# A change to a kernel

A Trainium2 kernel in Tile. Each change is traced through the code before it is run; then its result is given, and at the end why.

## The inputs

From the reference program:

~~~python
D_MODEL = 1024
BATCH = 1
SEQ = 1024
DEPTH = 1
HEAD_DIM = 64
N_ATTN_HEADS = 16
D_ATTN = N_ATTN_HEADS * HEAD_DIM
N_RWKV_HEADS = D_MODEL // HEAD_DIM
D_RWKV = N_RWKV_HEADS * HEAD_DIM
ROPE_DIM = HEAD_DIM // 4
ROPE_THETA = 500000.0
DILATED_GROUPS = ((128, 1), (512, 4), (2048, 16))
BLOCK = 128
DECAY_LORA = 64
ICLR_LORA = 64
GATE_LORA = 128
D_FF = -(-8 * D_MODEL // (3 * 256)) * 256
RMS_EPS = 1e-6
GN_EPS = 64e-5
N_BRANCHES = 2
D_SHIFTED = 3 * D_RWKV + DECAY_LORA + ICLR_LORA + GATE_LORA
D_IN_PROJ = 3 * D_ATTN + D_SHIFTED + N_BRANCHES * D_MODEL
kernel_name = "hybrid_dilated_attn_rwkv7_block"
_drawn_inputs = setup_inputs
def setup_inputs(seed: int = 0) -> dict:
    key = jax.random.key(seed)
    ks = jax.random.split(key, 22)
    f32 = jnp.float32
    L = DEPTH
    def nrm(k, shape, scale):
        return jax.random.normal(k, shape, f32) * scale
    return {
        "x": nrm(ks[0], (BATCH, SEQ, D_MODEL), 1.0),
        "norm_mix_g": 1.0 + nrm(ks[1], (L, D_MODEL), 0.02),
        "w_in": nrm(ks[2], (L, D_MODEL, D_IN_PROJ), D_MODEL ** -0.5),
        "shift_mu": jax.random.uniform(ks[3], (L, D_SHIFTED), f32),
        "decay_w0": jax.random.uniform(ks[4], (L, D_RWKV), f32, -6.0, 1.0),
        "decay_w2": nrm(ks[5], (L, DECAY_LORA, D_RWKV), 0.1 * DECAY_LORA ** -0.5),
        "iclr_a0": nrm(ks[6], (L, D_RWKV), 0.1),
        "iclr_a2": nrm(ks[7], (L, ICLR_LORA, D_RWKV), 0.1 * ICLR_LORA ** -0.5),
        "gate_g2": nrm(ks[8], (L, GATE_LORA, D_RWKV), GATE_LORA ** -0.5),
        "k_k": 0.85 + nrm(ks[9], (L, D_RWKV), 0.02),
        "k_a": 1.0 + nrm(ks[10], (L, D_RWKV), 0.02),
        "r_k": nrm(ks[11], (L, N_RWKV_HEADS, HEAD_DIM), 0.1),
        "ln_x_w": 1.0 + nrm(ks[12], (L, D_RWKV), 0.02),
        "ln_x_b": nrm(ks[13], (L, D_RWKV), 0.02),
        "proj_attn": nrm(ks[14], (L, D_ATTN, D_MODEL), D_ATTN ** -0.5),
        "proj_rwkv": nrm(ks[15], (L, D_RWKV, D_MODEL), D_RWKV ** -0.5),
        "w_out": nrm(ks[16], (L, D_MODEL, D_MODEL), D_MODEL ** -0.5),
        "norm_ffn_g": 1.0 + nrm(ks[17], (L, D_MODEL), 0.02),
        "ffn_w_gate": nrm(ks[18], (L, D_MODEL, D_FF), D_MODEL ** -0.5),
        "ffn_w_up": nrm(ks[19], (L, D_MODEL, D_FF), D_MODEL ** -0.5),
        "ffn_w_down": nrm(ks[20], (L, D_FF, D_MODEL), D_FF ** -0.5),
        "norm_final_g": 1.0 + nrm(ks[21], (D_MODEL,), 0.02),
    }
def setup_inputs(seed=0):
    import zlib
    import numpy as np
    out = dict(_drawn_inputs(seed))
    spreads = {}
    factors = {'norm_mix_g': 4.18,
     'decay_w2': 64.0,
     'iclr_a0': 4.132,
     'iclr_a2': 4.331,
     'k_k': 200.0,
     'k_a': 8.0,
     'ln_x_w': 200.0,
     'ln_x_b': 200.0,
     'norm_ffn_g': 31.512,
     'norm_final_g': 20.729}
    for name, (base, spread) in spreads.items():
        noise = np.random.default_rng([zlib.crc32(name.encode()), seed]).standard_normal(out[name].shape)
        drawn = base * np.exp(spread * noise) if base else spread * noise
        out[name] = __import__('jax').numpy.asarray(drawn.astype(out[name].dtype))
    for name, factor in factors.items():
        out[name] = (out[name] * factor).astype(out[name].dtype)
    return out
~~~

## The kernel

This version passes the check below. Parts that the changes do not touch are left out, as marked.

~~~python
from contextlib import ExitStack, nullcontext
import numpy as np
import concourse.bass as bass
import concourse.tile as tile
from concourse import mybir
from concourse.masks import make_identity
F32 = mybir.dt.float32
F32R = mybir.dt.float32r
BF16 = mybir.dt.bfloat16
AF = mybir.ActivationFunctionType
ALU = mybir.AluOpType
PSUM = bass.MemoryType.PSUM
P = 128
S = 1024
DM = 1024
KT = DM // P
NH = 16
HD = 64
NPAIR = NH // 2
HALF = 512
NF = 2816 // P
L = 64
NCH = HALF // L
UP = 4
UW = HALF // UP
NC = NCH // UP
NQ = S // UW
NEG = -1.0e30
UNITS = ((0, 0), (1, 0), (0, 1), (1, 1))
LAG = 2
SOFT = 24 + 4 * LAG + 16
EG = 1.0
S0 = 0.3
S1 = 0.7
SE = 0.6
PB = (4, 4)
GATES = ((), {6: (0, 1), 7: (2, 3), 8: (4,), 9: (5, 6), 10: (7,), 11: (8, 9), 12: (10,), 13: (11, 12), 14: (13, 14), 15: (15,)}, {})
DECAY = float(np.exp(np.float64(-0.5)))
C_K, C_V, C_SH, C_LORA, C_GLO, C_GA, C_GB = 1024, 2048, 3072, 6144, 6272, 6400, 7424
def host_constants():
    half = 8
    inv = np.float32(500000.0) ** (-np.arange(half, dtype=np.float32) * np.float32(2.0 / 16))
    ang = np.arange(S, dtype=np.float32)[:, None] * inv.astype(np.float32)[None, :]
    cos, sin = np.cos(ang).astype(np.float32).T, np.sin(ang).astype(np.float32).T
    rc = np.ones((P, S), np.float32)
    rs = np.zeros((P, S), np.float32)
    for h in range(2):
# ... lines 48 to 51 left out
        rs[o + 8 : o + 16] = sin
    d = 7 * P + np.arange(P)[:, None] - np.arange(S)[None, :]
    m = ((d >= 0) & (d <= 128)).astype(np.int64)
    m += (d >= 0) & (d <= 512) & (d % 4 == 0)
    m += (d >= 0) & (d % 16 == 0)
    nbias = np.where(m > 0, -np.log(np.maximum(m, 1)), -NEG).astype(np.float32)
    s = np.arange(L)[:, None]
    t = np.arange(L)[None, :]
    gm = np.concatenate([(s < t), (s <= t)], axis=1).astype(np.float32)
    gm = np.tile(gm, (2, 1))
    bones = np.kron(np.eye(2, dtype=np.float32), np.ones((HD, HD), np.float32))
    i16 = np.arange(L)
    om = ((i16[:, None] // 32 == i16[None, :] // 32) & (i16[:, None] % 32 < 16) & (i16[None, :] % 32 >= 16))
    reset = (np.arange(HALF) % L != 0).astype(np.float32)[None].repeat(P, 0)
    return {
        "c_rope": np.concatenate([rc, rs], axis=1),
# ... lines 68 to 70 left out
        "c_off16": np.tile(om.astype(np.float32), (2, 1)),
# ... lines 72 to 74 left out
VECS = [
# ... lines 76 to 80 left out
NV = 98
def by_pair(t):
    return t.rearrange("p (x t) -> p x t", x=UP)
def chain_of(gens):
    for g in gens:
        yield from g
def mixed(*jobs):
    live = [[g, (e - s) / n, s + 0.5 * (e - s) / n] for g, n, s, e in jobs]
    while live:
        j = min(live, key=lambda j: j[2])
        j[2] += j[1]
        try:
            next(j[0])
        except StopIteration:
            live.remove(j)
            continue
        yield j[0]
def run(*jobs, first_only=False):
    n = jobs[0][1]
    for g in mixed(*jobs):
        if g is jobs[0][0]:
            n -= 1
            if first_only and n == 0:
                return
class K:
    def __init__(self, ctx, tc, a):
        self.ctx, self.tc, self.nc, self.a = ctx, tc, tc.nc, a
        pool = lambda n, b, **k: ctx.enter_context(tc.tile_pool(name=n, bufs=b, **k))
        self.const = pool("const", 1)
        self.wp = pool("wp", 2)
        self.dram = pool("dram", 1, space=bass.MemoryType.DRAM)
        self.hp = pool("h", 1)
        self.psg_ctx = ExitStack()
        self.psg = self.psg_ctx.enter_context(tc.tile_pool(name="psg", bufs=2, space=PSUM, reuse_waits="tile"))
    def setup(self, n0):
        nc, a = self.nc, self.a
        self.xt = [n0.tile([P, DM], F32, tag="xt", name=f"xt{i}", bufs=8) for i in range(8)]
        for i in range(4):
            nc.sync.dma_start(self.xt[i], a["x"][0, i * P : (i + 1) * P, :])
        self.ident = self.const.tile([P, P], F32, name="ident")
        make_identity(nc, self.ident)
        self.eps = self.const.tile([P, 2], F32, name="eps")
        nc.vector.memset(self.eps[:, 0:1], 1e-6)
        nc.vector.memset(self.eps[:, 1:2], 64e-5)
        self.vec = self.const.tile([P, NV], F32, name="vec")
        self.omu = self.const.tile([P, 26], F32, name="omu")
        self.oka = self.const.tile([P, 8], F32, name="oka")
        nc.scalar.preload_act_table_set("sqrt_and_others")
        for names, eng in ((VECS[:1], nc.sync), (VECS[1:], nc.gpsimd)):
            rows = self.wp.tile([P, P], F32, tag="wraw", name=f"rows{len(names)}", bufs=3)
# ... lines 131 to 135 left out
            pt = self.psg.tile([P, HALF], F32, tag="g", name=f"pvec{len(names)}")
# ... lines 137 to 146 left out
    def v(self, name, i):
        o = V0[name] + i
        return self.vec[:, o : o + 1]
    def rstd(self, pool, src, name):
        nc = self.nc
        junk = pool.tile([P, DM], F32, tag="nj", name=f"nj_{name}", bufs=1)
        st = pool.tile([P, 2], F32, tag="nst", name=f"nst_{name}", bufs=4)
        nc.scalar.activation(junk, src, AF.Square, accum_out=st[:, 0:1])
        nc.scalar.activation(st[:, 0:1], st[:, 0:1], AF.Sqrt, bias=self.eps[:, 0:1], scale=1.0 / DM)
        nc.vector.reciprocal(out=st[:, 1:2], in_=st[:, 0:1])
        return st[:, 1:2]
    def act(self, name, half):
        return [self.hp.tile([P, KT, HALF], F32R, tag=f"{x}{half}", name=f"{name}{x}{half}") for x in ("hi", "lo")]
    def to_features(self, xs, dst, half, gname, psum):
        nc = self.nc
        hi, lo = dst
        for f in range(KT):
            pt = psum.tile([P, HALF], F32, tag="tr", name=f"trf_{gname}_{half}_{f}")
            for j in range(4):
                nc.tensor.transpose(pt[:, j * P : (j + 1) * P], xs[j][:, f * P : (f + 1) * P], self.ident)
            g = self.v(gname, f)
            nc.scalar.activation(hi[:, f, :], pt, AF.Copy, scale=g)
            nc.vector.scalar_tensor_tensor(out=lo[:, f, :], in0=pt, scalar=g, in1=hi[:, f, :],
                                           op0=ALU.mult, op1=ALU.subtract)
    def weights(self, src, name, lo_eng=None, pools=None, home=None):
# ... lines 172 to 175 left out
        for i in range(2):
            raw = self.wp.tile([P, n, P], F32, tag="wraw", name=f"wr_{name}_{i}", bufs=3)
            nc.sync.dma_start(raw, src[:, i * n : (i + 1) * n, :])
            whi, wlo = home[i] if home else (pl.tile([P, n, P], F32R, tag=tag, name=f"w{x}_{name}_{i}", bufs=b)
# ... lines 180 to 183 left out
        return out
    def gemm(self, w, act, half, name, psum=None):
        g = self.gemm_steps(w, act, half, name, psum)
        while True:
            try:
                next(g)
            except StopIteration as e:
                return e.value
    def gemm_steps(self, w, act, half, name, psum=None):
        nc = self.nc
        hi, lo = act[half]
        pg = (psum or self.psg).tile([P, HALF], F32, tag="g", name=f"pg_{name}_{half}")
# ... lines 196 to 204 left out
    def gemm_both(self, w, act, name, psum):
        nc = self.nc
        pgs = [psum.tile([P, HALF], F32, tag="g", name=f"pg_{name}_{u}") for u in range(2)]
        n = 3 * KT
        i = 0
        for k, (whi, wlo) in enumerate(w):
            for lw, x in ((whi, 0), (whi, 1), (wlo, 0)):
                for u in range(2):
                    nc.tensor.matmul(pgs[u], lw, act[u][x][:, k, :], start=(i == 0), stop=(i == n - 1),
                                     skip_group_check=True)
                i += 1
        return pgs
    def first_norm(self):
        nc, tc = self.nc, self.tc
        self.h = []
        with tc.tile_pool(name="n0", bufs=1) as pool, tc.tile_pool(name="n0p", bufs=3, space=PSUM) as ps:
            self.setup(pool)
            for half in range(2):
                xs = []
                for j in range(4):
                    i = half * 4 + j
                    xt = self.xt[i]
                    r = self.rstd(pool, xt, f"x{i}")
                    nc.vector.tensor_scalar(out=xt, in0=xt, scalar1=r, scalar2=None, op0=ALU.mult)
                    xs.append(xt)
                self.h.append(self.act("h", half))
                self.to_features(xs, self.h[half], half, "norm_mix_g", ps)
    def attention(self, oa, fill, ob, pb):
        nc, tc, a = self.nc, self.tc, self.a
        with ExitStack() as ctx:
            pool = lambda n, b, **k: ctx.enter_context(tc.tile_pool(name=n, bufs=b, reuse_waits="tile", **k))
            cp, self.sb = pool("ac", 1), pool("asb", 2)
            self.ps = pool("aps", 2, space=PSUM)
            self.rope = cp.tile([P, 2, S], F32, name="rope")
            nc.sync.dma_start(self.rope, a["c_rope"].rearrange("p (i s) -> p i s", i=2))
            self.nbias = cp.tile([P, S], F32, name="nbias")
            nc.sync.dma_start(self.nbias, a["c_bias"])
            self.qsw = [cp.tile([P, HALF], F32, name=f"qsw{i}") for i in range(2)]
# ... lines 243 to 246 left out
            run((self.attn_scores(0, *UNITS[0]), 4, 0.0, 1.0),
                (chain_of(self.gate_gemm(m) for m in fill.get(-1, ())), 9, 0.0, 1.0))
            for pr in range(NPAIR):
                if pr + 1 < NPAIR:
                    ms = fill.get(pr, ())
                    run((self.attn_soft(pr, oa), SOFT, 0.0, 1.0), (self.attn_gemm(pr + 1), 27, 0.0, EG),
                        (chain_of(self.gate_gemm(m) for m in ms), 9 * len(ms) + 1, EG, 1.0))
                else:
                    rest = chain_of([self.gate_gemm(m) for m in fill.get(pr, ())] + [self.proj_rwkv(ob, pb)])
                    run((self.attn_soft(pr, oa), SOFT, 0.0, 0.4), (rest, 80, 0.0, 1.0), first_only=True)
        return rest
    def attn_gemm(self, pr):
# ... lines 259 to 262 left out
        def put():
            if late:
                u, t = late.pop()
                pt = ps.tile([P, HALF], F32, tag="pt", name=f"ptv{pr}_{u}", bufs=2)
                for j in range(4):
                    nc.tensor.transpose(pt[:, j * P : (j + 1) * P], t[:, j * P : (j + 1) * P], self.ident)
                pv = pt.rearrange("p (j x d) -> p j x d", j=4, x=2)
                dst = vt[:, 4 * u : 4 * u + 4]
                nc.scalar.copy(dst[:, :, :, 0:HD], pv)
                nc.vector.tensor_tensor(out=dst[:, :, :, HD:P], in0=pv, in1=dst[:, :, :, 0:HD], op=ALU.subtract)
        vt = self.vt[pr] = sb.tile([P, 8, 2, P], F32R, tag="vt", name=f"vt{pr}", bufs=2)
        w = self.weights(w_in[:, C_V + pr * P : C_V + (pr + 1) * P], f"v{pr}", nc.gpsimd)
        for u in range(2):
            pg = yield from self.later(self.gemm_steps(w, h, u, f"v{pr}"), put)
            t = sb.tile([P, HALF], F32, tag="qk", name=f"vv{pr}_{u}", bufs=2)
# ... lines 278 to 281 left out
    def later(self, g, f):
        for n in range(100):
            if n == 2:
                f()
            try:
                next(g)
            except StopIteration as e:
                return e.value
            yield
    def attn_qk(self, pr, kind, off):
# ... lines 292 to 294 left out
        for u in range(2):
# ... lines 296 to 298 left out
            t = sb.tile([P, HALF], F32, tag="qk", name=f"qk_{nm}", bufs=2)
# ... lines 300 to 306 left out
            tmp = sb.tile([P, HALF], F32, tag="rt", name=f"rt_{nm}", bufs=2)
# ... lines 308 to 310 left out
            for hh in range(2):
                A, B = hh * HD, (1 - hh) * HD
                st = sb.tile([P, HALF], F32R, tag=f"st{kind}{hh}", name=f"st_{nm}_{hh}",
# ... lines 314 to 318 left out
                if kind == "q":
                    s2 = sb.tile([P, HALF], F32R, tag=f"sx{hh}", name=f"sx_{nm}_{hh}", bufs=3)
# ... lines 321 to 325 left out
    def attn_scores(self, pr, g, hh):
# ... lines 327 to 329 left out
        for j in range(4):
# ... lines 331 to 334 left out
            pb = sb.tile([P, (g + 1) * HALF], F32, tag=f"pb{g}", name=f"pb{nm}_{j}", bufs=PB[g])
            mn = sb.tile([P, 4], F32, tag="mn", name=f"mn{nm}_{j}", bufs=6)
            last = None
            for b in range(g + 1):
                n = min(HALF, nk - b * HALF)
                sc = ps.tile([P, HALF], F32, tag="sc", name=f"sc{nm}_{j}_{b}", bufs=3)
# ... lines 341 to 344 left out
                nc.vector.tensor_tensor_reduce(
                    out=pb[:, b * HALF : b * HALF + n], in0=sc[:, :n], in1=nbias[:, bo : bo + n],
                    scale=1.0, scalar=(3.0e38 if last is None else last), op0=ALU.add, op1=ALU.min,
                    accum_out=mn[:, b : b + 1])
                last = mn[:, b : b + 1]
            nc.scalar.activation(pb[:, :nk], pb[:, :nk], AF.Exp, bias=last, scale=-1.0, accum_out=mn[:, 2:3])
            nc.vector.reciprocal(out=mn[:, 3:4], in_=mn[:, 2:3])
            if j % 2 == 0:
                nc.vector.tensor_scalar(out=pb[:, :nk], in0=pb[:, :nk], scalar1=mn[:, 3:4], scalar2=None, op0=ALU.mult)
            else:
                nc.scalar.activation(pb[:, :nk], pb[:, :nk], AF.Copy, scale=mn[:, 3:4])
            probs.append(pb)
            yield
    def attn_values(self, pr, g, hh, oa):
# ... lines 359 to 361 left out
        if hh == 0:
            self.ob[g] = sb.tile([P, HALF], F32, tag="ob", name=f"ob{pr}_{g}", bufs=2)
        ob = self.ob[g]
        po = ps.tile([P, HALF], F32, tag="po", name=f"po{nm}", bufs=1)
        nkb = 4 * (g + 1)
        parts = []
        for kb in range(nkb + LAG):
            if kb < nkb:
                j0 = max(0, kb - 4 * g)
                c0 = j0 * P
                pt = ps.tile([P, HALF], F32, tag="pt", name=f"pt{nm}_{kb}", bufs=2)
                for j in range(j0, 4):
                    nc.tensor.transpose(pt[:, j * P : (j + 1) * P], probs[j][:, kb * P : (kb + 1) * P], self.ident)
                ph = sb.tile([P, HALF], F32R, tag="ph", name=f"ph{nm}_{kb}", bufs=3)
                pl = sb.tile([P, HALF], F32R, tag="pl", name=f"pl{nm}_{kb}", bufs=3)
# ... lines 377 to 385 left out
        A = hh * HD
# ... lines 387 to 390 left out
    def attn_soft(self, pr, oa):
        for i, (g, hh) in enumerate(UNITS):
# ... lines 393 to 397 left out
            else:
                nxt = None
            jobs = [(self.attn_values(pr, g, hh, oa), nv, 0.0, 1.0)]
            if nxt:
                jobs.append((nxt, 4, s0, e0))
            yield from mixed(*jobs)
    def shifted(self, sb, pg, i, u, prev, tag, nm, bufs):
        nc = self.nc
        tmp = self.wp.tile([P, HALF + 1], F32, tag="sh", name=f"sh_{nm}", bufs=2)
        if u == 0:
            nc.vector.memset(tmp[:, 0:1], 0.0)
        else:
            nc.vector.tensor_copy(tmp[:, 0:1], prev[:, HALF : HALF + 1])
        nc.scalar.activation(tmp[:, 1:], pg, AF.Copy, scale=self.v("shift_mu", i))
        xm = sb.tile([P, HALF], F32, tag=tag, name=f"xm_{nm}", bufs=bufs)
        nc.vector.scalar_tensor_tensor(out=xm, in0=pg, scalar=self.omu[:, i : i + 1], in1=tmp[:, 0:HALF],
                                       op0=ALU.mult, op1=ALU.add)
        return xm, tmp
    def lora(self, sd, ad, gd):
        nc, a, h, sb = self.nc, self.a, self.h, self.rb
        w_in = a["w_in"][0]
        R = (slice(0, HD), slice(HD, P))
        w2, g2 = (sb.tile([P, DM], F32, tag="uv", name=n, bufs=2) for n in ("w2", "g2"))
# ... lines 421 to 423 left out
        whh = sb.tile([P, 2, DM], F32R, tag="g", name="whh", bufs=2)
        wll = sb.tile([P, DM], F32R, tag="bk", name="wll", bufs=1)
        ghi, glo = (sb.tile([P, DM], F32R, tag="bkt", name=n, bufs=2) for n in ("ghi", "glo"))
# ... lines 427 to 433 left out
        for dst, nm, c0, i, tag in ((la, "lora", C_LORA, 24, "rk"), (gl, "glo", C_GLO, 25, "tt")):
            w = self.w_lora if dst is la else self.weights(w_in[:, c0 : c0 + P], nm)
            prev = None
            for u in range(2):
                pg = yield from self.gemm_steps(w, h, u, nm)
                xm, prev = self.shifted(sb, pg, i, u, prev, tag, f"{nm}{u}", 2)
                x2 = sb.tile([P, 2, HALF], F32R, tag=("ar" if dst is la else "uv"), name=f"{nm}x{u}", bufs=2)
# ... lines 441 to 452 left out
        for pr in range(NPAIR):
            ms = slice(pr * P, (pr + 1) * P)
            for u in range(2):
                cs = slice(u * HALF, (u + 1) * HALF)
                x, y = la[u], gl[u]
                for kind, dst, bias, parts in (
                    ("w", sd, "decay_w0", ((whh[:, 0, ms], x[:, 0, :]), (wll[R[0], ms], x[R[0], 0, :]))),
                    ("a", ad, "iclr_a0", ((whh[:, 1, ms], x[:, 1, :]), (wll[R[1], ms], x[R[1], 1, :]))),
                    ("g", gd, None, ((ghi[:, ms], y[:, 0, :]), (ghi[:, ms], y[:, 1, :]), (glo[:, ms], y[:, 0, :]))),
                ):
                    pg = self.rp.tile([P, HALF], F32, tag=("pm", "lv", "pm", "st")[n % 4], name=f"pl{kind}{pr}_{u}",
# ... lines 464 to 466 left out
                    t = sb.tile([P, HALF], F32, tag=("am", "gg", "sy", "sg")[n % 4], name=f"lt{kind}{pr}_{u}", bufs=1)
# ... lines 468 to 474 left out
    def rwkv(self, sd, ad, gd, ob, first, fill):
        nc, tc, a = self.nc, self.tc, self.a
        with ExitStack() as ctx:
            pool = lambda n, b, **k: ctx.enter_context(tc.tile_pool(name=n, bufs=b, reuse_waits="tile", **k))
            self.rc, self.rb = pool("rc", 1), pool("rb", 1)
            self.rp = pool("rp", 1, space=PSUM)
            self.gmask = self.rc.tile([P, P], F32, name="gmask")
            self.bones = self.rc.tile([P, P], F32R, name="bones")
            self.cent = self.rc.tile([P, P], F32, name="cent")
            self.reset = self.rc.tile([P, HALF], BF16, name="reset")
            self.off16 = self.rc.tile([P, L], F32, name="off16")
# ... lines 486 to 492 left out
            self.blk16 = self.rc.tile([P, 4], F32, name="blk16")
            nc.sync.dma_start(self.blk16, a["c_blk16"])
            self.td, self.tdt = (self.rc.tile([P, NCH, L], F32, name=n) for n in ("td", "tdt"))
            self.d2 = [self.dram.tile([2, 2 * NCH * 65 * L], F32, name=f"d2_{i}") for i in range(2)]
            nc.gpsimd.memset(self.td, 0.0)
            zero = self.td.rearrange("p c s -> p (c s)")
            for d in self.d2:
                for i in range(2):
                    flat = d[i].rearrange("(p f) -> p f", p=P)
                    nc.sync.dma_start(flat[:, :HALF], zero)
                    nc.sync.dma_start(flat[:, HALF:], zero[:, : flat.shape[1] - HALF])
            self.xm, self.svs, self.unit, self.feat, self.py, self.rk = {}, {}, {}, {}, {}, {}
            self.xd = {x: self.dram.tile([DM, S], F32, name=f"xd{x}") for x in "rkv"}
            dd = (sd, ad)
            N = 2 * NPAIR
            gates = lambda ms: [self.gate_gemm(m) for m in ms]
            pres, bons, outs, feats = {}, {}, {}, {}
            run((chain_of([self.lora(sd, ad, gd), self.rwkv_gemm([(q, "k") for q in range(UP)])]), 1, 0.0, 1.0))
            with tc.issue_after(self.last_sigmoid.ins):
                pre = nc.scalar.preload_act_table_set("natural_log_exp_and_others")
            with tc.issue_after(pre.ins):
                run((self.rwkv_feat(0, dd, "k"), 4, 0.1, 0.5), (self.rwkv_pre(0), 12, 0.6, 1.0),
                    (self.rwkv_feat(1, dd), 4, 0.7, 0.85), (self.rwkv_bonus(0), 2, 0.85, 1.0),
                    (self.rwkv_gemm([(q, x) for q in range(UP) for x in "rv"]), 18 * UP, 0.0, 0.6),
                    (chain_of(gates(first)), 9 * len(first) + 1, 0.6, 1.0))
            later = [(q, "k") for q in range(UP, NPAIR)] + [(q, x) for q in range(UP, NPAIR) for x in "rv"]
            for n in range(N):
# ... lines 520 to 522 left out
                later = later[k:]
                ms = fill.get(n, ())
                f += gates(ms)
                nf += 9 * len(ms)
                pres[n + 1], bons[n + 1] = self.rwkv_pre(n + 1), self.rwkv_bonus(n + 1)
                feats[n + 2], outs[n] = self.rwkv_feat(n + 2, dd), self.rwkv_out(n, gd, ob)
                own = {"last": pres.get(n), "pre": pres[n + 1] if n + 1 < N else None, "bonus": bons[n + 1] if n + 1 < N else None,
                       "feat": feats[n + 2] if n + 2 < N else None, "out": outs.get(n - 1)}
                run((self.unit_steps(n, own), len(self.ALONG), 0.0, 1.0), (chain_of(f), nf, 0.0, 1.0))
            for _ in outs[N - 1]:
                pass
    ALONG = (("last", "pre", "pre"), ("pre", "pre", "out"), ("out", "pre", "pre"), ("pre", "feat", "pre", "feat"),
             ("feat", "pre", "feat"), ("pre", "bonus", "pre", "bonus"))
    def unit_steps(self, n, own):
        chain = self.rwkv_chain(n)
        for along in self.ALONG:
            next(chain, None)
            for x in along:
                if own[x] is not None:
                    next(own[x], None)
            yield
    def rwkv_gemm(self, tiles):
        nc, a, sb = self.nc, self.a, self.rb
        h = self.h
        for pr, kind in tiles:
            i0 = {"r": 0, "k": 8, "v": 16}[kind]
            c0 = C_SH + (i0 + pr) * P
            w = self.weights(a["w_in"][0][:, c0 : c0 + P], f"s{kind}{pr}", nc.gpsimd)
            prev = None
            for u in range(2):
                pg = yield from self.gemm_steps(w, h, u, f"s{kind}{pr}")
                xm, prev = self.shifted(sb, pg, i0 + pr, u, prev, "xs", f"{kind}{pr}_{u}", 1)
                nc.sync.dma_start(self.xd[kind][pr * P : (pr + 1) * P, u * HALF : (u + 1) * HALF], xm)
                yield
    def gate_gemm(self, m):
        nc = self.nc
        c0 = C_GA + m * P
        w = self.weights(self.a["w_in"][0][:, c0 : c0 + P], f"sg{m}", nc.gpsimd)
        for u in range(2):
            pg = yield from self.gemm_steps(w, self.h, u, f"sg{m}")
            t = self.wp.tile([P, HALF], F32, tag="sh", name=f"gt{m}_{u}", bufs=2)
            nc.scalar.copy(t, pg)
            nc.sync.dma_start(self.gates[m * P : (m + 1) * P, u * HALF : (u + 1) * HALF], t)
            yield
    def head_parts(self, src, nm):
        nc, sb = self.nc, self.rb
        hi = sb.tile([P, HALF], F32R, tag="hsh", name=f"hsh_{nm}", bufs=1)
        lo = sb.tile([P, HALF], F32R, tag="hsl", name=f"hsl_{nm}", bufs=1)
        nc.scalar.copy(hi, src)
        nc.vector.tensor_tensor(out=lo, in0=src, in1=hi, op=ALU.subtract)
        return hi, lo
    def head_sums(self, parts, nm):
        nc = self.nc
        hi, lo = parts
        pss = self.rp.tile([P, HALF], F32, tag="st", name=f"pm{nm}", bufs=1)
        nc.tensor.matmul(pss, self.bones, hi, start=True, stop=False)
        nc.tensor.matmul(pss, self.bones, lo, start=False, stop=True)
        return pss
    def rsqrt(self, x, nm):
        nc, sb = self.nc, self.rb
        y = sb.tile([P, HALF], F32, tag="hsh", name=f"rq_{nm}", bufs=1)
        t = sb.tile([P, HALF], F32, tag="hsl", name=f"rt_{nm}", bufs=1)
        nc.scalar.activation(y, x, AF.Ln)
        nc.scalar.activation(y, y, AF.Exp, scale=-0.5)
        nc.scalar.activation(t, y, AF.Square)
        nc.vector.scalar_tensor_tensor(out=t, in0=x, scalar=-0.5, in1=t, op0=ALU.mult, op1=ALU.mult)
        nc.vector.scalar_tensor_tensor(out=x, in0=t, scalar=1.5, in1=y, op0=ALU.add, op1=ALU.mult)
    def block_of(self, d, n):
        pp, qd = n // NQ, n % NQ
        return d[UP * pp * P : UP * (pp + 1) * P, qd * UW : (qd + 1) * UW].rearrange("(x p) t -> p x t", x=UP)
    def loaded(self, n, kinds):
        for x in kinds:
            t = self.xm[x, n] = self.rb.tile([P, HALF], F32, tag=f"xm{x}", name=f"xm{x}_{n}", bufs=2)
            self.nc.sync.dma_start(by_pair(t), self.block_of(self.xd[x], n))
    def rwkv_feat(self, n, dd, kinds="krv"):
        nc, sb = self.nc, self.rb
        V, A_ = nc.vector, nc.scalar
        pp = n // NQ
        nm = f"{pp}_{n % NQ}"
        f = lambda tag, bufs=1, shape=None: sb.tile(shape or [P, HALF], F32, tag=tag, name=f"{tag}_{nm}", bufs=bufs)
        col = lambda n, x: self.v(n, UP * pp + x)
        ch = lambda t: t.rearrange("p (c t) -> p c t", t=L)
        TT, STT, TS = V.tensor_tensor, V.scalar_tensor_tensor, V.tensor_scalar
        sd, ad = dd
        sg, at = f("sg"), f("at", 2)
        xs = [slice(x * UW, (x + 1) * UW) for x in range(UP)]
        nc.sync.dma_start(by_pair(sg), self.block_of(sd, n))
        nc.sync.dma_start(by_pair(at), self.block_of(ad, n))
        self.loaded(n, kinds)
        k = self.xm["k", n]
        V.tensor_tensor_scan(sg, self.reset, sg, 0.0, op0=ALU.mult, op1=ALU.add)
        pt = f("pt", 3, [P, NCH, L + 1])
        V.memset(pt[:, :, 0:1], 1.0)
        A_.activation(pt[:, :, 1:], ch(sg), AF.Exp, scale=-DECAY)
        pi = f("pi", 2)
        A_.activation(pi, sg, AF.Exp, scale=DECAY)
        yield
        sq = f("sq")
        for x, c in enumerate(xs):
            A_.activation(sq[:, c], k[:, c], AF.Square, scale=col("k_k", x))
        parts = self.head_parts(sq, f"ss_{nm}")
        yield
        pss = self.head_sums(parts, f"ss_{nm}")
        TS(out=sq, in0=pss, scalar1=1e-24, scalar2=None, op0=ALU.max)
        yield
        self.rsqrt(sq, f"ss_{nm}")
        kk = f("kk", 2)
        for x, c in enumerate(xs):
            STT(out=kk[:, c], in0=k[:, c], scalar=col("k_k", x), in1=sq[:, c], op0=ALU.mult, op1=ALU.mult)
        ka = sq
        for x, c in enumerate(xs):
            A_.activation(ka[:, c], at[:, c], AF.Identity, scale=col("k_a", x),
                          bias=self.oka[:, UP * pp + x : UP * pp + x + 1])
        TT(out=k, in0=k, in1=ka, op=ALU.mult)
        TT(out=at, in0=at, in1=kk, op=ALU.mult)
        self.feat[n] = (pt, pi, kk, at)
        yield
    def rwkv_pre(self, n):
        nc, sb, ps = self.nc, self.rb, self.rp
        V, A_, T_ = nc.vector, nc.scalar, nc.tensor
        nm = f"{n // NQ}_{n % NQ}"
        f = lambda tag, bufs=1, shape=None: sb.tile(shape or [P, HALF], F32, tag=tag, name=f"{tag}_{nm}", bufs=bufs)
        pm = lambda n, shape=None: ps.tile(shape or [P, HALF], F32, tag="pm", name=f"pm{n}_{nm}", bufs=2)
# ... lines 646 to 649 left out
        TT, STT = V.tensor_tensor, V.scalar_tensor_tensor
        lv = lambda n, shape, tag="lv": ps.tile(shape, F32, tag=tag, name=f"lv{n}_{nm}", bufs=1)
        pt, pi, kk, at = self.feat[n]
        self.loaded(n, [x for x in "rv" if (x, n) not in self.xm])
        r, k, v = (self.xm[x, n] for x in "rkv")
# ... lines 655 to 662 left out
        d1 = self.dram.tile([NCH, 65 * P], F32, tag="d1", name=f"d1_{nm}", bufs=2)
# ... lines 664 to 691 left out
        st = sb.tile([P, NCH, L], F32, tag="sv", name=f"st_{nm}", bufs=2)
# ... lines 693 to 709 left out
        t16 = tp[:, 0]
# ... lines 711 to 739 left out
        Q = [slice(32 * i, 32 * i + 32) for i in range(4)]
        pw = lv("ta", [P, NCH, 32])
        for c in range(NCH):
            for hh in range(2):
                R = Q[2 * hh]
                T_.matmul(pw[R, c, :], tdt[R, c, 0:32], wt[R, c, 0:32], start=True, stop=True)
        for hh in range(2):
            R = Q[2 * hh]
# ... lines 748 to 770 left out
    def rwkv_bonus(self, n):
        V = self.nc.vector
        nm = f"{n // NQ}_{n % NQ}"
        r, k, v = (self.xm[x, n] for x in "rkv")
        rk = self.rk[n] = self.rb.tile([P, HALF], F32, tag="rk", name=f"rk_{nm}", bufs=2)
        for x in range(UP):
            c = slice(x * UW, (x + 1) * UW)
            V.scalar_tensor_tensor(out=rk[:, c], in0=r[:, c], scalar=self.v("r_k", UP * (n // NQ) + x), in1=k[:, c],
                                   op0=ALU.mult, op1=ALU.mult)
        parts = self.head_parts(rk, f"bonus_{nm}")
        yield
        pb = self.head_sums(parts, f"bonus_{nm}")
        V.tensor_tensor(out=rk, in0=pb, in1=v, op=ALU.mult)
    def rwkv_chain(self, n):
        nc, sb, ps = self.nc, self.rb, self.rp
        V, A_, T_ = nc.vector, nc.scalar, nc.tensor
        qd = n % NQ
        nm = f"{n // NQ}_{qd}"
        H0, H1 = slice(0, L), slice(L, P)
        heads = ((0, H0), (1, H1))
        ar, g, tt, st, uv, xv, bkt, pt = (self.unit[n][x] for x in "ar g tt st uv xv bkt pt".split())
        py = self.py[n] = ps.tile([P, HALF], F32, tag="py", name=f"py_{nm}", bufs=1)
        cp = lambda n, shape: ps.tile(shape, F32, tag="ch", name=f"ch{n}_{nm}", bufs=1)
        def outputs(part):
            for c in range(NCH):
                for hh, A in heads:
                    y = py[A, c * L : c * L + L]
                    if part == 0:
                        T_.matmul(y, st[A, c, :], ar[A, c, 1, :], start=(c == 0), stop=False, skip_group_check=True)
                    else:
                        T_.matmul(y, uv[:, c, hh, :], g[:, c, hh, 1, :], start=False, stop=(c == NCH - 1),
                                  skip_group_check=True)
        for c in range(NC):
            every = [(x, x * NC + c, hh, A) for x in range(UP) for hh, A in heads]
            px = cp(f"x{c}", [P, UP, L])
            for x, cx, hh, A in every:
                T_.matmul(px[A, x, :], ar[A, cx, 0, :], st[A, cx, :], start=True, stop=True)
            xt = sb.tile([P, UP, L], F32, tag="xt", name=f"xt_{nm}", bufs=1)
            V.tensor_tensor(out=xt, in0=px, in1=xv[:, c::NC, :], op=ALU.add)
            if c == NC - 1:
                outputs(0)
            yield
            pu = cp(f"u{c}", [P, UP, L])
            for x, cx, hh, A in every:
                T_.matmul(pu[A, x, :], tt[A, cx, :], xt[A, x, :], start=True, stop=True)
            V.tensor_copy(uv[H0, c::NC, 0, :], pu[H0])
            A_.copy(uv[H0, c::NC, 1, :], pu[H1])
            yield
            if not (qd == NQ - 1 and c == NC - 1):
                pd = cp(f"d{c}", [P, UP, L])
                for x, cx, hh, A in every:
                    T_.matmul(pd[A, x, :], bkt[:, cx, A], uv[:, cx, hh, :], start=True, stop=True)
                nst, c1 = (st, c + 1) if c < NC - 1 else (self.svs[n + 1], 0)
                nst = nst[:, c1::NC, :]
                V.tensor_tensor(out=nst, in0=pd, in1=st[:, c::NC, :], op=ALU.add)
                V.tensor_tensor(out=nst, in0=nst, in1=pt[:, c::NC, L : L + 1].broadcast_to([P, UP, L]), op=ALU.mult)
            if c == NC - 1:
                outputs(1)
            yield
    def rwkv_out(self, n, gd, ob):
        nc, sb = self.nc, self.rb
        A_, TT = nc.scalar, nc.vector.tensor_tensor
        nm = f"{n // NQ}_{n % NQ}"
        col = lambda v, x: self.v(v, UP * (n // NQ) + x)
        py, rk = self.py[n], self.rk[n]
        gt = sb.tile([P, HALF], F32, tag="gg", name=f"gg_{nm}", bufs=1)
        nc.sync.dma_start(by_pair(gt), self.block_of(gd, n))
        sq = sb.tile([P, HALF], F32, tag="sy", name=f"sy_{nm}", bufs=1)
        A_.activation(sq, py, AF.Square)
        parts = self.head_parts(sq, f"var_{nm}")
        yield
        pvr = self.head_sums(parts, f"var_{nm}")
        A_.activation(sq, pvr, AF.Identity, scale=1.0 / HD, bias=self.eps[:, 1:2])
        self.rsqrt(sq, f"var_{nm}")
        TT(out=sq, in0=py, in1=sq, op=ALU.mult)
        for x in range(UP):
            c = slice(x * UW, (x + 1) * UW)
            A_.activation(sq[:, c], sq[:, c], AF.Identity, scale=col("ln_x_w", x), bias=col("ln_x_b", x))
        TT(out=sq, in0=sq, in1=rk, op=ALU.add)
        TT(out=sq, in0=sq, in1=gt, op=ALU.mult)
        nc.sync.dma_start(self.block_of(ob, n), by_pair(sq))
    def load_act(self, src, halves, bufs):
        nc = self.nc
        n = 0
        for u, (hi, lo) in enumerate(halves):
            for k in range(KT):
                pool, tag, b = bufs[n % len(bufs)]
                n += 1
                raw = pool.tile([P, HALF], F32, tag=tag, name=f"or{src.tensor.name}{u}_{k}", bufs=b)
# ... lines 860 to 864 left out
    def proj_rwkv(self, ob, pb):
# ... lines 866 to 868 left out
        for m in range(KT):
            ms = slice(m * P, (m + 1) * P)
            w = self.weights(self.a["proj_rwkv"][0][:, ms], f"pb{m}")
            for u in range(2):
                pg = yield from self.gemm_steps(w, act, u, f"pb{m}")
                t = self.wp.tile([P, HALF], F32, tag="sh", name=f"pbt{m}_{u}", bufs=2)
# ... lines 875 to 877 left out
    def merge(self, x1, oa, pb, rest):
        nc, tc, a = self.nc, self.tc, self.a
        NQ = 4
        W = DM // NQ
        wq = []
        def w_quarter(pool, q):
            hi, lo = (pool.tile([P, KT, W], F32R, tag=f"{x}{q}", name=f"wo{x}{q}") for x in ("woh", "wol"))
            for k in range(0, KT, 2):
                raw = self.wp.tile([P, 2, W], F32, tag="wraw", name=f"wor{q}_{k}", bufs=3)
                src = a["w_out"][0][k * P : (k + 2) * P, q * W : (q + 1) * W]
                nc.sync.dma_start(raw, src.rearrange("(k p) m -> p k m", p=P))
                nc.scalar.copy(hi[:, k : k + 2, :], raw)
                nc.gpsimd.tensor_tensor(out=lo[:, k : k + 2, :], in0=raw, in1=hi[:, k : k + 2, :], op=ALU.subtract)
            wq.append((hi, lo))
        for i in range(8):
            nc.gpsimd.dma_start(x1[:, i, :], a["x"][0, i * P : (i + 1) * P, :])
        pool = lambda n, b, **k: tc.tile_pool(name=n, bufs=b, reuse_waits="tile", **k)
        with pool("woa", 1) as wa, pool("mgq", 2, space=PSUM) as ps:
            with pool("mg", 2) as sb, pool("oa", 1) as op, ExitStack() as pctx:
                ppool = lambda *x, **k: pctx.enter_context(pool(*x, **k))
                oact = [[op.tile([P, KT, HALF], F32R, name=f"oa{x}{u}") for x in ("hi", "lo")] for u in range(2)]
# ... lines 899 to 904 left out
                for m in range(KT):
# ... lines 906 to 912 left out
                    for u in range(2):
                        cs = slice(u * HALF, (u + 1) * HALF)
                        sa, sg = (sb.tile([P, HALF], F32, tag=x, name=f"{x}{m}_{u}") for x in ("sga", "sgb"))
                        t = self.wp.tile([P, HALF], F32, tag="sh", name=f"pbl{m}_{u}", bufs=2)
# ... lines 917 to 930 left out
            with pool("wod", 1) as wd, pool("wob", 1) as wb:
                for q in range(1, NQ):
                    w_quarter(wd if q == NQ - 1 else wb, q)
                for q, (whi, wlo) in enumerate(wq):
                    for i in range(8):
                        mhi, mlo = macts[i // 4]
                        ts_ = slice(i % 4 * P, (i % 4 + 1) * P)
                        pt = ps.tile([P, W], F32, tag="wo", name=f"wo{q}_{i}", bufs=3)
# ... lines 939 to 945 left out
    def second_norm(self, rp, x1):
        tc, nc = self.tc, self.nc
        acts, raws = [], {}
        with tc.tile_pool(name="n2", bufs=1, side="right", reuse_waits="tile") as pool, \
                tc.tile_pool(name="n2p", bufs=3, space=PSUM, side="right", reuse_waits="tile") as ps:
            for half in range(2):
                xs = []
                for j in range(4):
                    i = half * 4 + j
                    r = self.rstd(pool, x1[:, i, :], f"y{i}")
                    xt = pool.tile([P, DM], F32, tag="xt", name=f"yt{i}", bufs=5)
                    nc.vector.tensor_scalar(out=xt, in0=x1[:, i, :], scalar1=r, scalar2=None, op0=ALU.mult)
                    nc.gpsimd.dma_start(self.x1d[i * P : (i + 1) * P, :], x1[:, i, :])
                    xs.append(xt)
                hi, lo = self.act("h2", half)
                acts.append((hi, lo))
                for f in range(KT):
                    with tc.high_priority(400) if half == 0 else nullcontext():
                        pt = ps.tile([P, HALF], F32, tag="tr", name=f"trf_norm_ffn_g_{half}_{f}")
# ... lines 965 to 971 left out
                        if half == 0 or f < KT // 2:
                            if f % 2:
                                nc.vector.tensor_scalar(out=raw, in0=pt, scalar1=g, scalar2=None, op0=ALU.mult)
                            else:
                                nc.scalar.activation(raw, pt, AF.Copy, scale=g)
                            raws[half, f] = raw
        return acts, raws
    def second_sums(self, xp, sp4, s3, acts, raws, rpool):
        nc = self.nc
        H = KT // 2
        T_ = nc.vector.tensor_tensor
        s12 = xp.tile([P, 2, KT, HALF], F32R, tag="x1", name="s12")
        yield s12
        ss = rpool.tile([P, 4, HALF], F32, tag="ss", name="ss", bufs=1)
        hi, lo = acts[1]
        for k in range(H):
# ... lines 988 to 997 left out
            yield
    def split(self, src, hi, lo, eng=None):
        nc = self.nc
        nc.scalar.copy(hi, src)
        (eng or nc.vector).tensor_tensor(out=lo, in0=src, in1=hi, op=ALU.subtract)
    def ffn(self, xp, x1, out):
        nc, tc, a = self.nc, self.tc, self.a
        V, T_ = nc.vector, nc.tensor
        TT = V.tensor_tensor
        NP = NF // 2
        H = KT // 2
        fd = [self.dram.tile([7, P, HALF], F32, name=f"fd{j}") for j in range(NP)]
        td = [self.dram.tile([4, P, HALF], F32, name=f"td{j}") for j in range(NP)]
        FI = {n: i for i, n in enumerate(("A11", "S2", "A12", "S3", "S1", "A22", "S4"))}
        PRODS = (("A11", "B11", 0), ("S2", "T2", 1), ("A12", "B21", 0), ("S3", "T3", 1), ("S1", "T1", 0),
                 ("A22", "T4", 1), ("S4", "B22", 0))
        TI = {"T1": 0, "T3": 1, "T4": 2, "T2": 3}
        wdn = a["ffn_w_down"][0]
        def down_raw(p, j, home):
            pl, tag, b = home
            fn, wn, _ = PRODS[p]
            fr, wr = (pl.tile([P, HALF], F32, tag=tag, name=f"{x}{p}_{j}", bufs=b) for x in ("fr", "wr"))
            nc.sync.dma_start(fr, fd[j][FI[fn]])
            if wn in TI:
                src = td[j][TI[wn]]
            else:
                r0, c0 = 2 * j + (wn[1] == "2"), int(wn[2] == "2")
                src = wdn[r0 * P : (r0 + 1) * P, c0 * HALF : (c0 + 1) * HALF]
            nc.sync.dma_start(wr, src)
            return fr, wr
        pool = lambda n, b, **k: tc.tile_pool(name=n, bufs=b, reuse_waits="tile", **k)
        with ExitStack() as ctx:
            hs = ctx.enter_context(pool("hs", 1))
            sp4 = hs.tile([P, 2, H, HALF], F32R, name="sp4")
            s3 = hs.tile([P, H, HALF], F32, name="s3")
            rctx = ExitStack()
            rpool = rctx.enter_context(pool("n2r", 1))
            u0 = rpool.tile([P, 2, 2, HALF], F32R, tag="ss", name="fu0w", bufs=1)
            rp = [rpool.tile([P, n, HALF], F32, name=f"a{n}") for n in (H, KT)][::-1]
# ... lines 1037 to 1039 left out
            ft = lambda tag, nm, bufs: sb.tile([P, HALF], F32, tag=tag, name=nm, bufs=bufs)
            def finish(j, f):
                s1, s2, s3, s4 = (ft("fs", f"fs{x}_{j}", 4) for x in "1234")
                P_ = nc.gpsimd.tensor_tensor
                P_(out=s1, in0=f["A21"], in1=f["A22"], op=ALU.add)
                P_(out=s2, in0=s1, in1=f["A11"], op=ALU.subtract)
                P_(out=s3, in0=f["A11"], in1=f["A21"], op=ALU.subtract)
                P_(out=s4, in0=f["A12"], in1=s2, op=ALU.subtract)
                for n, t in (("A11", f["A11"]), ("A22", f["A22"]), ("A12", f["A12"]), ("S1", s1), ("S2", s2), ("S3", s3),
                             ("S4", s4)):
                    (nc.gpsimd if j == NP - 1 else nc.sync).dma_start(fd[j][FI[n]], t)
            def down_sums(j):
                w = sw.tile([P, 2, 2, HALF], F32, tag="wr", name=f"wd{j}", bufs=4)
                src = a["ffn_w_down"][0][2 * j * P : (2 * j + 2) * P, :]
                nc.sync.dma_start(w, src.rearrange("(x p) (n m) -> p x n m", p=P, n=2))
                b11, b12, b21, b22 = w[:, 0, 0], w[:, 0, 1], w[:, 1, 0], w[:, 1, 1]
                P_ = nc.gpsimd.tensor_tensor
                P_(out=b11, in0=b12, in1=b11, op=ALU.subtract)
                P_(out=b12, in0=b22, in1=b12, op=ALU.subtract)
                P_(out=b22, in0=b22, in1=b11, op=ALU.subtract)
                P_(out=b21, in0=b21, in1=b22, op=ALU.subtract)
                nc.sync.dma_start(td[j].rearrange("x p m -> p x m"), w.rearrange("p x n m -> p (x n) m"))
            def load(j):
                r = {}
                for kind, name in (("g", "ffn_w_gate"), ("u", "ffn_w_up")):
                    t = r[kind] = sw.tile([P, KT, 2, P], F32, tag="wr", name=f"w{kind}{j}", bufs=4)
                    src = a[name][0][:, 2 * j * P : (2 * j + 2) * P]
                    nc.sync.dma_start(t.rearrange("p k x m -> p k (x m)"), src.rearrange("(k p) m -> p k m", p=P))
                return r
            f = {}
            sums = self.second_sums(xp, sp4, s3, acts, raws, rpool)
            s12 = next(sums)
            for x in range(2):
                fsl = slice(x * P, (x + 1) * P)
                wg = self.weights(a["ffn_w_gate"][0][:, fsl], f"fg{x}")
                wu = self.weights(a["ffn_w_up"][0][:, fsl], f"fu{x}", pools=(sb, "uu", 4),
                                  home=None if x else [[u0[:, i, y].rearrange("p (k m) -> p k m", m=P) for y in range(2)]
                                                       for i in range(2)])
                for u in range(2):
# ... lines 1079 to 1083 left out
                    if u == 1 or x == 1:
                        next(sums)
                if x == 1:
                    next(sums)
            hi, lo = acts[1]
            for k in range(H):
# ... lines 1090 to 1096 left out
            A = {"A11": of(acts[0], k0), "A12": of(acts[0], k1), "A22": of(acts[1], k1), "S3": of(acts[1], k0),
                 "S1": two(s12, k0), "S2": two(s12, k1), "S4": two(sp4, k0)}
            finish(0, f)
            ORDER = (("A11", "B11", "a"), ("S2", "T2", "b"), ("A12", "B21", "a"), ("S3", "T3", "c"), ("S1", "T1", "d"),
                     ("A22", "T4", "c"), ("S4", "B22", "d"))
            early = []
            steps = [(j, p, kind) for j in range(1, NP) for p in range(7) for kind in "gu"]
            tsum, ops, banks, res, feats = {}, {}, {}, {}, {}
            def prep(j, p, kind):
                if p == 0 and kind == "g":
# ... lines 1107 to 1114 left out
                P_ = nc.gpsimd.tensor_tensor
                if p == 0:
                    t1 = self.wp.tile([P, H, P], F32, tag="wraw", name=f"t1{nm}", bufs=3)
                    t2 = sb.tile([P, H, P], F32, tag="t2", name=f"t2{nm}", bufs=2)
# ... lines 1119 to 1128 left out
                hi = self.wp.tile([P, H, P], F32R, tag="whi", name=f"fh{nm}_{p}", bufs=3)
                lo = self.wp.tile([P, H, P], F32R, tag="wlo", name=f"fl{nm}_{p}", bufs=3)
                self.split(src, hi, lo)
                ops[j, p, kind] = hi, lo
            def products(j, p, kind):
# ... lines 1134 to 1137 left out
                if first:
                    banks[kind, bank] = ps.tile([P, HALF], F32, tag="m", name=f"m{kind}{bank}{j}")
# ... lines 1140 to 1147 left out
            def evacuate(j, p, kind, pm):
# ... lines 1149 to 1152 left out
                P_ = nc.gpsimd.tensor_tensor
                F = feats.setdefault(j, {})
# ... lines 1155 to 1181 left out
            LEAD = 2
# ... lines 1183 to 1188 left out
        with ExitStack() as ctx:
# ... lines 1190 to 1192 left out
            u2, u3 = (up.tile([P, 4, HALF], F32, name=n) for n in ("du2", "du3"))
            x1 = xp.tile([P, 8, DM], F32, tag="x1", name="x1b")
            gf = up.tile([P, DM], F32, name="gnf", bufs=1)
            keep = []
            def operand(p, j):
                fr, wr = early.pop(0) if early else down_raw(p, j, (sb, "raw", 8))
                if p == 6 and j < KT:
                    (fh, fl), (wh, wl) = ((h[:, j, :], l[:, j, :]) for h, l in keep)
                else:
                    fh, fl, wh, wl = (pl.tile([P, HALF], F32R, tag=x, name=f"d{x}{p}_{j}", bufs=b) for pl, x, b in
                                      ((sb, "fh", 4), (sb, "fl", 4), (self.wp, "whi", 3), (self.wp, "wlo", 3)))
                self.split(fr, fh, fl)
                self.split(wr, wh, wl)
                return fh, fl, wh, wl
            def mm(pt, o, i, n, first, last):
                fh, fl, wh, wl = o
                ts_ = slice(i * P, (i + 1) * P)
                for x, (lw, rx) in enumerate(((fh, wh), (fh, wl), (fl, wh))):
                    T_.matmul(pt, lw[:, ts_], rx, start=(first and n == 0 and x == 0),
                              stop=(last and x == 2), skip_group_check=True)
            lo_, up_ = slice(0, HALF), slice(HALF, DM)
            st = {}
            def square(i, n):
                if i not in st:
                    st[i] = up.tile([P, 4], F32, tag="zst", name=f"zst{i}", bufs=8)
                junk = up.tile([P, HALF], F32, tag="zj", name=f"zj{i}_{n}", bufs=2)
                nc.scalar.activation(junk, x1[:, i, n * HALF : (n + 1) * HALF], AF.Square, accum_out=st[i][:, n : n + 1])
            def store(i):
                s = st[i]
                V.tensor_scalar(out=s[:, 0:1], in0=s[:, 0:1], scalar1=1.0 / DM, scalar2=1e-6, op0=ALU.mult, op1=ALU.add)
                nc.scalar.activation(s[:, 2:3], s[:, 1:2], AF.Sqrt, bias=s[:, 0:1], scale=1.0 / DM)
                V.reciprocal(out=s[:, 3:4], in_=s[:, 2:3])
                for n in range(2):
                    ns = slice(n * HALF, (n + 1) * HALF)
                    V.scalar_tensor_tensor(out=x1[:, i, ns], in0=x1[:, i, ns], scalar=s[:, 3:4], in1=gf[:, ns],
                                           op0=ALU.mult, op1=ALU.mult)
                    nc.sync.dma_start(out[0, i * P : (i + 1) * P, ns], x1[:, i, ns])
            def done(p, i, pt):
                P_ = nc.gpsimd.tensor_tensor
# ... lines 1232 to 1251 left out
            LEAD = 2
            o = {}
            for s in range(-LEAD, len(seq)):
# ... lines 1255 to 1266 left out
                if first and j == 0:
                    banks[b] = [ps.tile([P, HALF], F32, tag="o", name=f"o{p}_{i}") for i in range(4)]
# ... lines 1269 to 1279 left out
def block(ctx, tc, a, out):
    k = K(ctx, tc, a)
    d = {n: k.dram.tile([DM, S], F32, name=n) for n in ("oa", "ob", "pb", "sd", "ad", "gd")}
    k.gates = k.dram.tile([2 * DM, S], F32, name="gates")
    k.first_norm()
    k.rwkv(d["sd"], d["ad"], d["gd"], d["ob"], *GATES[:2])
    rest = k.attention(d["oa"], GATES[2], d["ob"], d["pb"])
    k.x1d = k.dram.tile([S, DM], F32, name="x1d")
    xp = ctx.enter_context(tc.tile_pool(name="x1", bufs=1, reuse_waits="tile"))
    x1 = xp.tile([P, 8, DM], F32, tag="x1", name="x1")
    k.merge(x1, d["oa"], d["pb"], rest)
    k.ffn(xp, x1, out)
_INS = ["x", "norm_mix_g", "w_in", "shift_mu", "decay_w0", "decay_w2", "iclr_a0", "iclr_a2", "gate_g2", "k_k", "k_a",
        "r_k", "ln_x_w", "ln_x_b", "proj_attn", "proj_rwkv", "w_out", "norm_ffn_g", "ffn_w_gate", "ffn_w_up",
        "ffn_w_down", "norm_final_g"]
def kernel(**inputs):
# ... lines 1296 to 1299 left out
    for name in _INS:
        arr = np.ascontiguousarray(inputs[name])
        arrays[f"in_{name}_dram"] = arr
        aps[name] = nc.dram_tensor(f"in_{name}_dram", arr.shape, mybir.dt.from_np(arr.dtype), kind="ExternalInput").ap()
    for name, arr in host_constants().items():
        arr = np.ascontiguousarray(arr)
        arrays[f"in_{name}_dram"] = arr
        aps[name] = nc.dram_tensor(f"in_{name}_dram", arr.shape, mybir.dt.from_np(arr.dtype), kind="ExternalInput").ap()
    out = nc.dram_tensor("out_0_dram", (1, S, DM), F32, kind="ExternalOutput").ap()
# ... lines 1309 to 1313 left out
~~~

## The check

Each version is built for the chip and then run in the instruction-level simulator with its race detector on. The run must end, and the outputs must be finite and agree with the reference within bounds. A version can fail by a data race, a semaphore race, a deadlock, NaN or inf, wrong values, a read of memory that it has not written, or a refusal by the build. The simulator fills memory that was never written with NaN and refuses most reads of bytes that still belong to an earlier tile. Tile gives a tile its slot at its first write; tiles of one tag take their slots in the order in which the code first writes them, while other ready work may be reordered; a deadlock over slots is found when the kernel is built.

## Change 1, to the kernel above

~~~diff
--- before.py
+++ after.py
@@ -516,6 +516,9 @@
                     (self.rwkv_gemm([(q, x) for q in range(UP) for x in "rv"]), 18 * UP, 0.0, 0.6),
                     (chain_of(gates(first)), 9 * len(first) + 1, 0.6, 1.0))
             later = [(q, "k") for q in range(UP, NPAIR)] + [(q, x) for q in range(UP, NPAIR) for x in "rv"]
+            pres[1] = self.rwkv_pre(1)
+            for _ in range(4):
+                next(pres[1])
             for n in range(N):
                 k = 2
                 f = [self.rwkv_gemm(later[:k])] if later else []
@@ -524,15 +527,16 @@
                 ms = fill.get(n, ())
                 f += gates(ms)
                 nf += 9 * len(ms)
-                pres[n + 1], bons[n + 1] = self.rwkv_pre(n + 1), self.rwkv_bonus(n + 1)
+                pres[n + 2], bons[n + 1] = self.rwkv_pre(n + 2), self.rwkv_bonus(n + 1)
                 feats[n + 2], outs[n] = self.rwkv_feat(n + 2, dd), self.rwkv_out(n, gd, ob)
                 own = {"last": pres.get(n), "pre": pres[n + 1] if n + 1 < N else None, "bonus": bons[n + 1] if n + 1 < N else None,
-                       "feat": feats[n + 2] if n + 2 < N else None, "out": outs.get(n - 1)}
+                       "feat": feats[n + 2] if n + 2 < N else None, "out": outs.get(n - 1),
+                       "ahead": pres[n + 2] if n + 2 < N else None}
                 run((self.unit_steps(n, own), len(self.ALONG), 0.0, 1.0), (chain_of(f), nf, 0.0, 1.0))
             for _ in outs[N - 1]:
                 pass
-    ALONG = (("last", "pre", "pre"), ("pre", "pre", "out"), ("out", "pre", "pre"), ("pre", "feat", "pre", "feat"),
-             ("feat", "pre", "feat"), ("pre", "bonus", "pre", "bonus"))
+    ALONG = (("last", "out", "pre"), ("pre", "out"), ("pre", "pre", "feat"), ("bonus", "feat"),
+             ("pre", "feat", "feat"), ("pre", "bonus", "pre", "ahead", "ahead", "ahead", "ahead"))
     def unit_steps(self, n, own):
         chain = self.rwkv_chain(n)
         for along in self.ALONG:
~~~

### Trace

1. The diff, hunk by hunk.
 - Hunk 1: before the unit loop, `pres[1] = self.rwkv_pre(1)` is made and advanced four steps.
 - Hunk 2: each unit n now makes `pres[n + 2]` instead of `pres[n + 1]`, and `own` gains "ahead".
 - Hunk 3: `ALONG` is reordered. It moves the steps of out, pre, feat and bonus against each other. Tags touched through them include `hsh`, `hsl`, `rk`, `xm*`, `at`, `kk`, `pi`, `pt`, `sv`, and PSUM `st`, `py`, `pm`, `lv`.

2. Step counts. The last `run` before the unit loop gives `rwkv_pre(0)` 12 steps. The old table has 11 "pre" plus one "last". The new rows hold 1+1+2+0+1+2 = 7 "pre", one "last" and four "ahead", which is again 12. feat: 1+1+2 = 4. bonus: 2. out: 2. N = 2*NPAIR = 16. At n = 14 and 15 `pres[n + 2]` is made but never advanced, because "ahead" is None. No step goes missing.

3. Does "ahead" read `self.feat[n + 2]` before it exists? `self.feat[n] = (pt, pi, kk, at)` runs in feat's fourth step, in row 5; "ahead" is in row 6. For hunk 1, `rwkv_feat(1, dd)` is driven to its end by the preceding `run`. Closed by these orders.

4. Does out still precede the next `py`? `py` has bufs=1. The chain has 3 yields times NC = 2, so six steps; `outputs(0)` first writes `py` in step 4, row 4. `rwkv_out(n-1)` reads the older `py` in rows 1 and 2. `rk` has bufs=2: bonus(n+1) writes it in row 4, after out(n-1) read its slot in row 2. Closed.

5. Does feat(n+2) overwrite `xm` still in use? With bufs=2 it takes the slot of unit n in row 3. bonus(n) ended in unit n-1, and pre(n)'s last step is in row 1. Closed as far as printed.

6. The scratch `hsh`/`hsl` and PSUM `st`, each bufs=1. Users include: `head_parts` allocates `hsh` and `hsl`; `head_sums` reads them into a tile with `tag="st"`; `rsqrt` allocates `hsh` and `hsl` again. Each of feat, bonus and out yields between `head_parts` and `head_sums`. Can two users overlap now?
 - Old rows 4 to 6: feat, feat, feat, feat, then bonus, bonus. Each pair is closed before the next opens.
 - New rows 1 and 2: out step 1, out step 2. Nothing that visibly uses these tags falls between them.
 - New row 4: ("bonus", "feat"). bonus step 1 writes `hsh_bonus`, `hsl_bonus` and yields. Then feat step 2 calls `head_parts(sq, ...)`, writing `hsh_ss`, `hsl_ss`.
 - New row 5: feat step 3 is `head_sums`, writing `pmss` in `st`; feat step 4 is `rsqrt`.
 - New row 6: bonus step 2 is `head_sums(parts, ...)`, writing `pmbonus` in `st`.

7. Follow it at n = 0: bonus(1) and feat(2) both exist.
 - `hsh_ss` needs the one `hsh` slot, held by `hsh_bonus` until its last reader, the matmul `nc.tensor.matmul(pss, self.bones, hi, ...)` of row 6.
 - That matmul is the first write of `pmbonus`. The `st` tag gives slots in code order, so `pmss` must be first written, and released, before it.
 - `pmss` is first written by the matmul that reads `hsh_ss`.
 So `hsh_ss` waits for `pmbonus`, `pmbonus` for `pmss`, and `pmss` for `hsh_ss`. `hsl` makes the same cycle.

8. Could reordering of ready work break it? The matmul into `pmbonus` has its operands ready, but it cannot take a slot ahead of an earlier tile of its own tag. Another engine's work does not help, since it removes none of the waits of the cycle. The slot is not simply overwritten, because a release depends on all accessors, the row-6 reader included. The question stays open on no side: the cycle stands at every unit with both bonus(n+1) and feat(n+2).

9. Remaining: "ahead" starts pre(n+2) before pre(n+1)'s "last" step, which might collide on bufs=1 tiles. Most of `rwkv_pre` is left out, so this is not judged. PSUM use does not grow: no tag or bufs value is changed.

10. Weighing. Steps 2 to 5 close. Steps 6 to 8 give a circular wait over `hsh`/`hsl` and the `st` bank, certain from the first unit and found when slots are allotted, before any value is computed. The forecast is a deadlock at the build.

Verdict before the run: it deadlocks (chance of passing: 4 in 100).

### Result

The version deadlocked.

~~~text
DeadlockException: Deadlock detected!
Tile gg_0_1_3186 (needed by I-3187, InstDMACopy from kernel.py::841) is waiting for a slot of tag 'gg' of pool 'rb' (bufs=1); all of that tag's slots are held by gg_0_0_2633.
Tile at_0_4_3363 (needed by I-3365, InstDMACopy from kernel.py::614) is waiting for a slot of tag 'at' of pool 'rb' (bufs=2); all of that tag's slots are held by at_0_2_2257, at_0_3_2810.
Tile xmk_4_3366 (needed by I-3367, InstDMACopy from kernel.py::600) is waiting for a slot of tag 'xmk' of pool 'rb' (bufs=2); all of that tag's slots are held by xmk_2_2260, xmk_3_2813.
Tile xmr_4_3368 (needed by I-3369, InstDMACopy from kernel.py::600) is waiting for a slot of tag 'xmr' of pool 'rb' (bufs=2); all of that tag's slots are held by xmr_2_2262, xmr_3_2815.
Tile sq_0_3_2898 (needed by I-2899, InstActivation from kernel.py::626) is waiting for a slot of tag 'sq' of pool 'rb' (bufs=1); all of that tag's slots are held by sq_0_2_2345.
Tile hsh_ss_0_2_2350 (needed by I-2352, InstTensorCopy from kernel.py::575) is waiting for a slot of tag 'hsh' of pool 'rb' (bufs=1); all of that tag's slots are held by hsh_bonus_0_1_2341.
Tile xmv_3_2817 (needed by I-2818, InstDMACopy from kernel.py::600) is waiting for a slot of tag 'xmv' of pool 'rb' (bufs=2); all of that tag's slots are held by xmv_1_1804, xmv_2_2264.
Tile pt_0_4_3373 (needed by I-3374, InstMemset from kernel.py::619) is waiting for a slot of tag 'pt' of pool 'rb' (bufs=3); all of that tag's slots are held by pt_0_1_1807, pt_0_2_2267, pt_0_3_2820.
Tile sg_0_5_3915 (needed by I-3917, InstDMACopy from kernel.py::613) is waiting for a slot of tag 'sg' of pool 'rb' (bufs=1); all of that tag's slots are held by sg_0_4_3362.
Tile t16_0_3_3270 (needed by I-3272, InstMemset from kernel.py::715) is waiting for a slot of tag 't16' of pool 'rb' (bufs=1); all of that tag's slots are held by t16_0_2_2717.
[cut]
~~~

## Trying a fix

Step 7 found it: `hsh_ss_0_2_2350` waits for the single `hsh` slot, held by `hsh_bonus_0_1_2341`, which is the cycle through `hsh` and `st` of bonus(1) and feat(2). The first "bonus" of row 4 sets it off; bonus must open after feat closes.

~~~diff
--- before.py
+++ after.py
@@ -536,6 +536,6 @@
             for _ in outs[N - 1]:
                 pass
-    ALONG = (("last", "out", "pre"), ("pre", "out"), ("pre", "pre", "feat"), ("bonus", "feat"),
-             ("pre", "feat", "feat"), ("pre", "bonus", "pre", "ahead", "ahead", "ahead", "ahead"))
+    ALONG = (("last", "out", "pre"), ("pre", "out"), ("pre", "pre", "feat"), ("feat",),
+             ("pre", "feat", "feat"), ("pre", "bonus", "pre", "bonus", "ahead", "ahead", "ahead", "ahead"))
     def unit_steps(self, n, own):
         chain = self.rwkv_chain(n)
~~~

Feat now finishes `head_parts`, `head_sums` and `rsqrt` by row 5, before bonus opens in row 6, so the `hsh`, `hsl` and `st` slots pass on in code order. Bonus sits against pre as in the passing kernel, and all counts stay at 4, 2, 2 and 12. The risk is "ahead": left-out lines of `rwkv_pre` may hold a tile with bufs=1 until "last", which the first cycle would have hidden. A pass is somewhat likelier. Chance of passing: 66 in 100.

The patched version passed the check.

The run confirms that feat closing before bonus opens removes the cycle; the patched version was not run on a chip. The patch cures the fault for the check and keeps all four "ahead" steps. It gives up bonus step 1 ahead of feat in row 4. The forecast's "ahead" risk rested on left-out lines and did not show in this check. Opening bonus only after feat closes is one sufficient order, not the only one: by the printed lines, both bonus steps could also run before feat step 2, and `hsh`, `hsl` and `st` would then also pass on in one order. That order was not run.

## Why change 1 failed

The deciding rule is the check's own: tiles of one tag are first written in the order in which the code writes them, and a slot passes on only after its tile's last use. Two users that meet `hsh` in one order and `st` in the other therefore wait on each other. The `st` link is not among the printed lines of the message, which is cut; it follows from the code order of the `head_sums` calls, in which `pmss` comes before `pmbonus`, and from the rule on first writes. The old rows ran all feat steps before the first bonus step.

On a chip. The build stops while the instructions are being ordered, so no program exists and nothing reaches a chip.

On a chip. The build stops while the instructions are being ordered, so no program exists and nothing reaches a chip.

The trace in hindsight. Steps 6 to 8 decided it and hold. The message bears out the `hsh` link at n = 0; the `st` link rests on the code. Step 9 left the "ahead" collision unjudged because most of `rwkv_pre` is left out. The patched version keeps all four "ahead" steps and passed, so no such collision stopped it in this check.

To carry over. When generator steps that share tags are reordered, list for each tag its slots and the order of first writes and last reads. Where a tile waits for a slot, check that at least one holder's last use does not wait in turn, through another tag's order or its data, for that tile. If two users meet every shared tag in the same order, and each tile's last use comes in the code before the first write that needs its slot, no such cycle arises between them.
